# A change to a kernel

A Trainium2 kernel in Tile for eight cores. Each change is traced through the code before it is run; then its result is given, and at the end why.

## The inputs

From the reference program:

~~~python
D_MODEL = 1024
BATCH = 1
SEQ = 1024
DEPTH = 1
POOL_WINDOWS = (2, 4, 8, 16)
POOL_GROUP = D_MODEL // 8
POOL_WIDTH = POOL_GROUP * len(POOL_WINDOWS)
N_HEADS = 8
HEAD_DIM = 64
ATTN_WIDTH = N_HEADS * HEAD_DIM
KV_LATENT = 128
IDX_HEADS = 8
IDX_DIM = 64
TOPK_MAX = 256
Q_BLOCK = 128
D_FF = 4 * D_MODEL
NUM_BUCKETS = 32
MAX_DISTANCE = 128
MAX_EXACT = NUM_BUCKETS // 2
ALPHA = (2 * DEPTH) ** 0.25
BETA = (8 * DEPTH) ** -0.25
LN_EPS = 1e-5
MIX_WIDTH = POOL_WIDTH + ATTN_WIDTH
SPLIT_SIZES = (POOL_WIDTH, ATTN_WIDTH, KV_LATENT, IDX_HEADS * IDX_DIM, IDX_DIM, IDX_HEADS)
D_IN = sum(SPLIT_SIZES)
SPLIT_POINTS = tuple(int(v) for v in np.cumsum(SPLIT_SIZES)[:-1])
kernel_name = "hymba_pool_dsa_deepnorm_trunk"
_drawn_inputs = setup_float32
def setup_float32(seed: int = 0) -> dict:
    key = jax.random.key(0)
    ks = jax.random.split(key, 20)
    def nrm(k, shape, scale):
        return jax.random.normal(k, shape, jnp.float32) * scale
    L = DEPTH
    return {
        "x": nrm(ks[0], (BATCH, SEQ, D_MODEL), 1.0),
        "emb_ln_g": 1.0 + nrm(ks[1], (D_MODEL,), 0.02),
        "emb_ln_b": nrm(ks[2], (D_MODEL,), 0.02),
        "rel_bias": nrm(ks[3], (NUM_BUCKETS, N_HEADS), 0.5),
        "w_in": nrm(ks[4], (L, D_MODEL, D_IN), D_MODEL ** -0.5),
        "pool_w": nrm(ks[5], (L, len(POOL_WINDOWS), POOL_GROUP, POOL_GROUP), POOL_GROUP ** -0.5),
        "pool_scale": 1.0 + nrm(ks[6], (L, POOL_WIDTH), 0.02),
        "kv_norm_g": 1.0 + nrm(ks[7], (L, KV_LATENT), 0.02),
        "w_uk": nrm(ks[8], (L, KV_LATENT, N_HEADS, HEAD_DIM), KV_LATENT ** -0.5),
        "w_uv": nrm(ks[9], (L, KV_LATENT, N_HEADS, HEAD_DIM), KV_LATENT ** -0.5 * BETA),
        "w_o": nrm(ks[10], (L, MIX_WIDTH, D_MODEL), MIX_WIDTH ** -0.5 * BETA),
        "ln1_g": 1.0 + nrm(ks[11], (L, D_MODEL), 0.02),
        "ln1_b": nrm(ks[12], (L, D_MODEL), 0.02),
        "w_up": nrm(ks[13], (L, D_MODEL, D_FF), D_MODEL ** -0.5),
        "w_down": nrm(ks[14], (L, D_FF, D_MODEL), D_FF ** -0.5 * BETA),
        "ln2_g": 1.0 + nrm(ks[15], (L, D_MODEL), 0.02),
        "ln2_b": nrm(ks[16], (L, D_MODEL), 0.02),
    }
def setup_float32(seed=0):
    import zlib
    import numpy as np
    out = dict(_drawn_inputs(seed))
    spreads = {}
    factors = {'emb_ln_b': 2.691,
     'rel_bias': 6.246,
     'pool_scale': 8.0,
     'kv_norm_g': 8.0,
     'ln1_g': 2.713,
     'ln1_b': 2.799,
     'ln2_g': 2.853,
     'ln2_b': 2.857}
    for name, (base, spread) in spreads.items():
        noise = np.random.default_rng([zlib.crc32(name.encode()), seed]).standard_normal(out[name].shape)
        drawn = base * np.exp(spread * noise) if base else spread * noise
        out[name] = __import__('jax').numpy.asarray(drawn.astype(out[name].dtype))
    for name, factor in factors.items():
        out[name] = (out[name] * factor).astype(out[name].dtype)
    return out
def setup_inputs():
    return {k: jnp.asarray(v).astype(jnp.bfloat16) for k, v in setup_float32(0).items()}
~~~

## The kernel

This version passes the check below. Lines that stand in the diff are not repeated here, as marked.

~~~python
import math
from statistics import NormalDist
import numpy as np
import concourse.bass as bass
from concourse import mybir
from concourse.libnrt import PhysicalAddress
from concourse.replica_groups import get_dma_mask_from_physical, logical_to_physical_core_id
BF = mybir.dt.bfloat16
F16 = mybir.dt.float16
F32 = mybir.dt.float32
F32R = mybir.dt.float32r
AF = mybir.ActivationFunctionType
OP = mybir.AluOpType
NEG = -1.0e30
ALPHA = 2.0 ** 0.25
EPS = 1e-5
DAMP = (1.0, 0.8, 0.6, 0.4, 0.3, 0.3)
# ... lines 18 to 29 stand in the diff
                z = NormalDist().inv_cdf(1.0 - min(256.0 / n, 1.0 - 0.2 / n))
                t[r, q, 1] = z
                t[r, q, 8 : 8 + NIT] = np.array(DAMP) / (n * max(NormalDist().pdf(z), 0.15))
            t[r, q, 2] = 0.0 if n > 256 else -2.0e29
# ... lines 34 to 44 stand in the diff
    for g, w in enumerate((2, 4, 8, 16)):
        for t in range(16):
            c[0, 0, g, t] = w / min(t + 1, w)
    return c.reshape(8, 1, 64)
def _bucket_onehot():
    oh = np.zeros((32, 2048), np.float32)
    for j in range(2048):
        n = max(1023 - j, 0)
        if n < 16:
            b = n
        else:
            v = np.log(np.float32(n) / np.float32(16)) / np.float32(math.log(8.0)) * np.float32(16)
            b = min(16 + int(v), 31)
        oh[b, j] = 1.0
    return oh
def _bf16(a):
    import ml_dtypes
    return np.asarray(a, np.float32).astype(ml_dtypes.bfloat16)
def kernel(tc, ins, outs):
    nc = tc.nc
    out = outs[0]
    V, S, G, T = nc.vector, nc.scalar, nc.gpsimd, nc.tensor
    cr_d = nc.inline_tensor(_const_rows(), name="constr")
# ... lines 68 to 80 stand in the diff
            dma.ins,
            trig.ins.name,
            mybir.DependencyInfo(mybir.DependencyClass.Sync, mybir.DependencyReason.DATA),
            reason="bulk load issued after the send",
        )
    with tc.sbuf_pool(name="cst", bufs=1) as cp, tc.sbuf_pool(name="ring", bufs=12) as rp, tc.psum_pool(
        name="ps", bufs=1
    ) as pp, tc.manual_schedule():
        def mm_bank(shape, dt=F32):
            return pp.tile(shape, dt, name="mmb", tag="mm", bufs=4)
        def sc_bank(shape, dt=F32):
            return pp.tile(shape, dt, name="scb", tag="sc", bufs=2)
        def acc_bank():
            return pp.tile([128, 512], F32, name="accb", tag="acc", bufs=2)
        def ring(shape, dt, name):
            return rp.tile(shape, dt, name=name, tag="ring", bufs=12)
# ... lines 97 to 105 stand in the diff
        nc.scalar.dma_start(out=gcb[:, 1, :], in_=ins["emb_ln_b"][:].rearrange("(k p) -> p k", p=128), allow_slow_non_contiguous=True)
        wi = ins["w_in"][0].rearrange("(k p) n -> p k n", p=128)
        w_ik = cp.tile([128, 8, 136], BF, name="w_ik")
        w_c = cp.tile([128, 8, 128], BF, name="w_c")
        w_iq = ring([128, 8, 512], BF, "w_iq")
        relb = cp.tile([32, 8], BF, name="relb")
        ohtab = ring([128, 2, 2048], BF, "ohtab")
        oh, tab_s = ohtab[0:32, 0, :], ohtab[0:8, 1, :]
        nc.sync.dma_start(out=relb[:], in_=ins["rel_bias"][:, :])
        nc.sync.dma_start(out=oh, in_=oh_d[:, :])
        nc.sync.dma_start(out=w_ik[:, :, 64:136], in_=wi[:, :, 1664:1736])
        nc.sync.dma_start(out=w_c[:], in_=wi[:, :, 1024:1152])
        nc.sync.dma_start(out=w_iq[:], in_=wi[:, :, 1152:1664])
        kvg = cp.tile([128, 1], BF, name="kvg")
        nc.sync.dma_start(out=kvg[:], in_=ins["kv_norm_g"][0].rearrange("(p o) -> p o", o=1))
        nc.sync.dma_start(out=cbt[:], in_=cb_d[:, :])
        cr = cp.tile([128, 16], F32, name="cr")
        nc.gpsimd.dma_start(out=cr[:], in_=cr_d[bass.ds(pid, 1), :, :].rearrange("a p c -> p (a c)"))
        corr = cp.tile([128, 64], F32, name="corr")
        nc.gpsimd.dma_start(out=corr[:], in_=corr_d[bass.ds(pid, 1), 0, :].partition_broadcast(128))
        idf = cf[:, 0:128]
        mhalf = cf[:, 136:137]
# ... lines 128 to 135 stand in the diff
                T.matmul(d[:], wz[:, 0:128], (wz if src is None else src)[:, 0:512], start=True, stop=True)
        warm(12)
        kpi = cp.tile([128, 1024], F16, name="kpi", tag="p2", bufs=4)
        G.iota(kpi[:], [[1, 1024]], base=0, channel_multiplier=0, allow_small_or_imprecise_dtypes=True)
        gcol = cp.tile([128, 2, 8], F32, name="gcol")
        G.tensor_copy(gcol[:], gcb[:])
        def rstd(mv, tagn, eps):
            ve = small("ve" + tagn)
            V.tensor_scalar(out=ve[:], in0=mv[:, 1:2], scalar1=eps, scalar2=None, op0=OP.add)
            rs = small("rs" + tagn)
            G.tensor_tensor(out=rs[:], in0=ve[:], in1=mhalf, op=OP.pow)
            return rs
        st0 = cp.tile([128, 2, 6], F32, name="st0")
        for j in range(2):
            V.bn_stats(st0[:, j, :], x[:, j * 512 : (j + 1) * 512])
        mv0 = small("mv0", 2)
        V.bn_aggr(mv0[:], st0[:].rearrange("p a b -> p (a b)"))
# ... lines 153 to 163 stand in the diff
            V.tensor_scalar(
                out=xn[:, j * 512 : j * 512 + 512],
                in0=x[:, j * 512 : j * 512 + 512],
                scalar1=mv0[:, 0:1],
                scalar2=rs0[:],
                op0=OP.subtract,
                op1=OP.mult,
            )
        causal(0)
        tabp = [acc_bank(), acc_bank(), sc_bank([128, 512]), sc_bank([128, 512])]
        for j in range(2):
            pt = mm_bank([128, 4, 128])
            for k in range(4):
                T.transpose(pt[:, k, :], xn[:, (4 * j + k) * 128 : (4 * j + k + 1) * 128], idf)
            for t in (2 * j, 2 * j + 1):
                T.matmul(tabp[t][0:8, :], relb[:], oh[:, t * 512 : (t + 1) * 512], start=True, stop=True)
            warm(4)
            for k in range(4):
                kk = 4 * j + k
                if k == 3:
                    S.activation(xt[:, kk, :], pt[:, k, :], AF.Identity, bias=gcol[:, 1, kk : kk + 1], scale=gcol[:, 0, kk : kk + 1])
                else:
                    V.tensor_scalar(
                        out=xt[:, kk, :], in0=pt[:, k, :], scalar1=gcol[:, 0, kk : kk + 1], scalar2=gcol[:, 1, kk : kk + 1], op0=OP.mult, op1=OP.add
                    )
            S.copy(xTh[:, 4 * j : 4 * j + 4, :], xt[:, 4 * j : 4 * j + 4, :])
            (G if j == 0 else V).tensor_tensor(
                out=xTl[:, 4 * j : 4 * j + 4, :], in0=xt[:, 4 * j : 4 * j + 4, :], in1=xTh[:, 4 * j : 4 * j + 4, :], op=OP.subtract
            )
# ... lines 193 to 203 stand in the diff
            T.matmul(pik[:], w_ik[:, k, 0:128], xTh[:, k, :], start=(k == 0), stop=False)
        for k in range(8):
            T.matmul(pik[:], w_ik[:, k, 0:128], xTl[:, k, :], start=False, stop=(k == 7))
        for k in range(8):
            T.matmul(pc[:], xTh[:, k, :], w_c[:, k, :], start=(k == 0), stop=(k == 7))
        S.copy(agA[:], pik[:])
        with tc.collective(replica_groups=grp, shared_outs=[allA, allC[:]], sems=2) as cc:
            rA, rC = cc.sems
            incA = cc.remote_dma_broadcast_einops(allA, agA[:], remote_sem=rA, repeat="R p f -> S p R f")
            csq = cp.tile([128, 128], F32, name="csq")
            css = small("css")
            S.activation(csq[:], pc[:], AF.Square, accum_out=css[:])
            cve = small("cve")
            V.tensor_scalar(out=cve[:], in0=css[:], scalar1=1.0 / 128, scalar2=EPS, op0=OP.mult, op1=OP.add)
            crs = small("crs")
# ... lines 219 to 237 stand in the diff
                    g = 2 * g2 + gg
                    for k in range(8):
                        lw = w_iq[:, k, g * 128 : (g + 1) * 128]
                        T.matmul(pq[:, gg, :], lw, xTh[:, k, :], start=(k == 0), stop=False)
                        T.matmul(pq[:, gg, :], lw, xTl[:, k, :], start=False, stop=(k == 7))
                    if g == 0:
# ... lines 244 to 259 stand in the diff
        nc.sync.dma_start(out=w_uk[:], in_=ins["w_uk"][0].rearrange("c h d -> c (h d)"))
        w_u = ring([128, 8, 512], BF, "w_u")
# ... lines 262 to 270 stand in the diff
        psc = cp.tile([128, 4], BF, name="psc")
        nc.sync.dma_start(out=psc[:], in_=ins["pool_scale"][0].rearrange("(g p) -> p g", p=128), allow_slow_non_contiguous=True)
        w_uv = cp.tile([128, 512], BF, name="w_uv")
        nc.sync.dma_start(out=w_uv[:], in_=ins["w_uv"][0].rearrange("c h d -> c (h d)"))
# ... lines 275 to 304 stand in the diff
        for g in range(4):
            T.transpose(pw[:, g, :], w_uk[:, g * 128 : (g + 1) * 128], idb)
        S.copy(wukT[:], pw[:])
        qT = cp.tile([128, 4, 128], BF, name="qT")
        pq = mm_bank([128, 4, 128])
        for g in range(4):
# ... lines 311 to 351 stand in the diff
        G.tensor_scalar(out=slk[:], in0=cr[:, 8 : 8 + NIT], scalar1=ssd[:], scalar2=0.0, op0=OP.mult, op1=OP.add)
        off = small("off", NIT)
        G.tensor_scalar(out=off[:], in0=slk[:], scalar1=-251.5, scalar2=0.0, op0=OP.mult, op1=OP.add)
        junk = cp.tile([128, 1024], BF, name="junk", tag="h2", bufs=2)
        def count(th):
            cnt = cp.tile([128, 1], F32, name="cnt", bufs=2)
            V.tensor_scalar(out=junk[:], in0=ssb[:], scalar1=th[:], scalar2=0.0, op0=OP.is_ge, op1=OP.add, accum_out=cnt[:])
            return cnt
        cnt = count(th)
        for i in range(NIT):
            base = cp.tile([128, 1], F32, name="base", bufs=2)
            G.tensor_tensor(out=base[:], in0=th[:], in1=off[:, i : i + 1], op=OP.add)
            th = cp.tile([128, 1], F32, name="th", bufs=2)
# ... lines 365 to 371 stand in the diff
        jj = small("jj")
        V.tensor_scalar(out=jj[:], in0=cnt[:], scalar1=-1.0, scalar2=255.0, op0=OP.mult, op1=OP.add)
        V.tensor_scalar(out=jj[:], in0=jj[:], scalar1=0.0, scalar2=7.0, op0=OP.max, op1=OP.min)
        pick = small("pick", 8)
        thr = small("thr")
# ... lines 377 to 414 stand in the diff
        for j in range(2):
            wt = ring([128, 4, 1024], BF, "w_o%d" % j)
            nc.sync.dma_start(out=wt[:], in_=ins["w_o"][0].rearrange("(k p) n -> p k n", p=128)[:, 4 * j : 4 * j + 4, :])
            w_o.append(wt)
        wu = []
        for f in range(8):
            wt = ring([128, 8, 512], BF, "up%d" % f)
            d = nc.sync.dma_start(out=wt[:], in_=ins["w_up"][0].rearrange("(k p) n -> p k n", p=128)[:, :, f * 512 : (f + 1) * 512])
            if f == 0:
                gate(d, trig["U"])
            wu.append(wt)
        mixT = cp.tile([128, 8, 128], BF, name="mixT")
        mix = [acc_bank() for _ in range(2)]
        for k in range(8):
            mo = mix[k // 4][:, (k % 4) * 128 : (k % 4) * 128 + 128]
            T.matmul(mo, xTh[:, k, :], idb, start=(k % 4 == 0), stop=False)
            T.matmul(mo, xTl[:, k, :], idb, start=False, stop=False)
        def wo(k):
            for n in range(2):
                T.matmul(mix[n][:], mixT[:, k, :], w_o[k // 4][:, k % 4, n * 512 : n * 512 + 512], start=False, stop=(k == 7))
        def pool_out():
            po = mm_bank([128, 4, 128])
            for g in range(4):
                T.matmul(po[:, g, :], pwt[:, g, :], pooled[:, g, :], start=True, stop=True)
            for g in range(4):
                S.activation(mixT[:, g, :], po[:, g, :], AF.Copy, scale=pscf[:, g : g + 1])
        oT = cp.tile([128, 8, 128], BF, name="oT")
# ... lines 442 to 532 stand in the diff
            nc.sync.dma_start(out=wt[:], in_=ins["w_down"][0].rearrange("(f p) n -> p f n", p=128)[:, 4 * f : 4 * f + 4, :])
            wd.append(wt)
            if f == 1:
                gb = {}
                for nme in ("ln2_g", "ln2_b"):
                    gb[nme] = cp.tile([128, 1024], BF, name=nme)
                    nc.sync.dma_start(out=gb[nme][:], in_=ins[nme][0].partition_broadcast(128))
        def acc_stats(acc, tagn):
            st = cp.tile([128, 2, 6], F32, name="st" + tagn)
            for j in range(2):
                V.bn_stats(st[:, j, :], acc[j][:])
            mv = small("mv" + tagn, 2)
            V.bn_aggr(mv[:], st[:].rearrange("p a b -> p (a b)"))
            rs = rstd(mv, tagn, EPS / ALPHA**2)
            nmr = small("nmr" + tagn)
            V.scalar_tensor_tensor(out=nmr[:], in0=mv[:, 0:1], scalar=-1.0, in1=rs[:], op0=OP.mult, op1=OP.mult)
            return mv, rs, nmr
        mv1, rs1, nmr1 = acc_stats(mix, "1")
        x1n = cp.tile([128, 1024], BF, name="x1n", tag="h2", bufs=2)
        x1T = cp.tile([128, 8, 128], BF, name="x1T")
        V.tensor_scalar(out=x1n[:, 0:512], in0=mix[0][:], scalar1=mv1[:, 0:1], scalar2=rs1[:], op0=OP.subtract, op1=OP.mult)
        S.activation(x1n[:, 512:1024], mix[1][:], AF.Identity, bias=nmr1[:], scale=rs1[:])
        for j in range(2):
            pt = mm_bank([128, 4, 128], BF)
            for k in range(4):
                T.transpose(pt[:, k, :], x1n[:, (4 * j + k) * 128 : (4 * j + k + 1) * 128], idb)
            for k in range(4):
                kk = 4 * j + k
                if k % 2 == 0:
                    V.tensor_scalar(out=x1T[:, kk, :], in0=pt[:, k, :], scalar1=g1c[:, 0, kk : kk + 1], scalar2=g1c[:, 1, kk : kk + 1], op0=OP.mult, op1=OP.add)
                else:
                    S.activation(x1T[:, kk, :], pt[:, k, :], AF.Identity, bias=g1c[:, 1, kk : kk + 1], scale=g1c[:, 0, kk : kk + 1])
        hT = cp.tile([128, 32, 128], BF, name="hT")
        for f4 in range(8):
            ph = mm_bank([128, 4, 128])
            for f in range(4):
                for k in range(8):
                    T.matmul(ph[:, f, :], wu[f4][:, k, f * 128 : f * 128 + 128], x1T[:, k, :], start=(k == 0), stop=(k == 7))
            hr = cp.tile([128, 4, 128], F32, name="hr", tag="p2", bufs=4)
            S.activation(hr[:], ph[:], AF.Relu, scale=ALPHA**-0.5)
            V.tensor_tensor(out=hT[:, f4 * 4 : f4 * 4 + 4, :], in0=hr[:], in1=hr[:], op=OP.mult)
        acc = [acc_bank() for _ in range(2)]
        for k in range(8):
            T.matmul(acc[k // 4][:, (k % 4) * 128 : (k % 4) * 128 + 128], x1T[:, k, :], idb, start=(k % 4 == 0), stop=False)
        for f0, n in [(f0, n) for f0 in range(0, 32, 8) for n in range(2)]:
            for f in range(f0, f0 + 8):
                T.matmul(acc[n][:], hT[:, f, :], wd[f // 4][:, f % 4, n * 512 : n * 512 + 512], start=False, stop=(f == 31))
        ev = [ring([128, 8, 512], BF, "every%d" % j) for j in range(2)]
        for e in ev:
# ... lines 582 to 588 stand in the diff
        V.tensor_tensor(out=y[:, 512:1024], in0=y[:, 512:1024], in1=gb["ln2_g"][:, 512:1024], op=OP.mult)
        V.tensor_tensor(out=ob[:, 512:1024], in0=y[:, 512:1024], in1=gb["ln2_b"][:, 512:1024], op=OP.add)
        with tc.collective(replica_groups=grp, shared_outs=[e[:] for e in ev], sems=2) as cc:
            for arm in tc.SwitchCoreId([mybir.EngineType.Pool], n=256):
                me = arm.logical % 8
                dst = PhysicalAddress.from_phys(logical_to_physical_core_id(arm.logical % 128 - me, arm.node_id_4), node_id=arm.pa.node_id)
                if me:
                    for j in range(2):
                        cc.remote_dma(
                            ev[j][:, me, :],
                            ob[:, j * 512 : j * 512 + 512],
                            remote_sem=cc.sems[j],
                            pid=dst.pnc,
                            routing_id=dst.rid,
                            dma_engine_mask=get_dma_mask_from_physical(arm.pa.phys, dst.phys),
                        )
                else:
                    cc.wait_entry_barrier(synchronizes=[e[:] for e in ev])
                    for j in range(2):
                        total = 0
                        for r in range(1, 8):
                            src = logical_to_physical_core_id(arm.logical % 128 + r, arm.node_id_4)
                            total += get_dma_mask_from_physical(src, arm.pa.phys).bit_count()
# ... lines 612 to 618 stand in the diff
~~~

## The check

Each version is built for the chip and then run in the instruction-level simulator with its race detector on. The run must end, and the outputs must be finite and agree with the reference within bounds. A version can fail by a data race, a semaphore race, a deadlock, NaN or inf, wrong values, a read of memory that it has not written, or a refusal by the build. The simulator fills memory that was never written with NaN and refuses most reads of bytes that still belong to an earlier tile. Tile gives a tile its slot at its first write; tiles of one tag take their slots in the order in which the code first writes them, while other ready work may be reordered; a deadlock over slots is found when the kernel is built. The race detector takes semaphore waits and drains, with what follows from them, as order. Queue order serves between TensorE's matmuls and transposes, except in the row-tile case below; on another engine it does not order a compute instruction's write after an earlier compute instruction's read, whatever the distance. It also counts as data races, when nothing orders them, two engines on one PSUM bank and 32-partition quadrant, reads included; two matmuls from different row tiles of one tiling mode into one bank and quadrant; and two Pool instructions in which different Q7 cores both read or both write the same 16 partitions, the cores being counted from each operand's start partition. A wait on an engine's compute instruction covers its earlier compute instructions. Most reads of SBUF or PSUM bytes last written under another tensor's name are refused, padding included.

## Change 1, to the kernel above

~~~diff
--- before.py
+++ after.py
@@ -18,12 +18,12 @@
 NIT = len(DAMP)
 BIG = 3.0e38
 def input_shard_spec():
-    return {"x": (None, ("core_a", "core_b", "hbm"), None)}
+    return {}
 def _const_rows():
     t = np.zeros((8, 128, 16), np.float32)
     for r in range(8):
         for q in range(128):
-            pos = 128 * r + q
+            pos = 512 * (q // 64) + 64 * r + q % 64
             n = pos + 1
             t[r, q, 0] = pos
             if n > 256:
@@ -34,11 +34,16 @@
             t[r, q, 3] = 0.0 if r == 0 else 1.0
     return t
 def _const_f32():
-    t = np.zeros((128, 138), np.float32)
+    t = np.zeros((128, 522), np.float32)
     t[:, 0:128] = np.eye(128)
     t[:, 128:136] = np.arange(8)
     t[:, 136] = -0.5
     t[:, 137] = 0.5
+    for q in range(128):
+        for hf in range(2):
+            t[q, 138 + hf * 128 + hf * 64 + q % 64] = 1.0
+    t[0:64, 394:458] = 1.0
+    t[64:128, 458:522] = 1.0
     return t
 def _pool_corr():
     c = np.ones((8, 1, 4, 16), np.float32)
@@ -68,13 +73,16 @@
     cf_d = nc.inline_tensor(_const_f32(), name="constf")
     corr_d = nc.inline_tensor(_pool_corr(), name="pcorr")
     oh_d = nc.inline_tensor(_bf16(_bucket_onehot()), name="bucketonehot")
-    cb = np.zeros((128, 256), np.float32)
+    cb = np.zeros((128, 512), np.float32)
     cb[:, 0:128] = np.eye(128)
     for q in range(128):
-        cb[q, 128 + 127 - q] = 1.0
+        cb[q, 128 + 64 * (q // 64) + 63 - q % 64] = 1.0
+        cb[q, 256 + 128 * (q // 64) + q % 64] = 1.0
+        cb[q, 256 + 128 * (q // 64) + 64 + q % 64] = 1.0
     cb_d = nc.inline_tensor(_bf16(cb), name="constb")
     tab_d = nc.dram_tensor("bias_tab", [8, 2048], BF)
     pid = nc.gpsimd.partition_id()
+    pid_s = nc.sync.partition_id()
     grp = [list(range(8))]
     def gate(dma, trig):
         tc.add_manual_dep(
@@ -97,9 +105,10 @@
         def small(name, n=1):
             return cp.tile([128, n], F32, name=name)
         x = cp.tile([128, 1024], BF, name="x", tag="xob")
-        nc.sync.dma_start(out=x[:], in_=ins["x"][0, :, :])
-        cf = cp.tile([128, 138], F32, name="cf")
-        cbt = cp.tile([128, 256], BF, name="cbt")
+        for hf in range(2):
+            nc.sync.dma_start(out=x[hf * 64 : hf * 64 + 64, :], in_=ins["x"][0, bass.ds(pid_s * 64 + hf * 512, 64), :])
+        cf = cp.tile([128, 522], F32, name="cf")
+        cbt = cp.tile([128, 512], BF, name="cbt")
         nc.scalar.dma_start(out=cf[:], in_=cf_d[:, :])
         gcb = cp.tile([128, 2, 8], BF, name="gcb")
         nc.scalar.dma_start(out=gcb[:, 0, :], in_=ins["emb_ln_g"][:].rearrange("(k p) -> p k", p=128), allow_slow_non_contiguous=True)
@@ -128,8 +137,13 @@
         half = cf[:, 137:138]
         idb = cbt[:, 0:128]
         flip = cbt[:, 128:256]
+        dup = cbt[:, 256:512]
+        dsel = cf[:, 138:394].rearrange("p (h r) -> p h r", h=2)
+        bones = cf[:, 394:522]
+        iqD = cp.tile([128, 4, 2, 128], F32R, name="iqD")
         wz = cp.tile([128, 512], BF, name="wz")
         V.memset(wz[:], 0.0)
+        V.memset(iqD[:].bitcast(F32), 0.0)
         def warm(n, src=None):
             d = mm_bank([128, 512])
             for _ in range(n):
@@ -153,11 +167,13 @@
         rs0 = rstd(mv0, "0", EPS)
         G.tensor_copy(w_ik[:, :, 0:64], w_ik[:, :, 64:128])
         cmask = cp.tile([128, 1024], BF, name="cmask")
+        ssb = cp.tile([128, 1024], F32, name="ssb")
+        G.memset(ssb[0:64, 512:1024], NEG)
         def causal(j):
             sl_ = slice(j * 512, j * 512 + 512)
             G.tensor_scalar(out=cmask[:, sl_], in0=kpi[:, sl_], scalar1=cr[:, 0:1], scalar2=NEG, op0=OP.is_gt, op1=OP.mult)
-        xn = cp.tile([128, 1024], F32, name="xn", tag="big4k", bufs=3)
-        xt = cp.tile([128, 8, 128], F32, name="xt", tag="big4k", bufs=3)
+        xn = cp.tile([128, 1024], F32, name="xn", tag="big4k", bufs=2)
+        xt = cp.tile([128, 8, 128], F32, name="xt", tag="big4k", bufs=2)
         xTh = cp.tile([128, 8, 128], BF, name="xTh")
         xTl = cp.tile([128, 8, 128], BF, name="xTl")
         for j in range(2):
@@ -193,11 +209,11 @@
         causal(1)
         agA = cp.tile([128, 128], F32R, name="agA")
         agC = cp.tile([128, 128], BF, name="agC")
-        agU = cp.tile([128, 64], BF, name="agU")
+        agU = cp.tile([128, 128], BF, name="agU")
         ad = ring([128, 2, 8, 128], F32R, "allA_diag")
         allA, diag = ad[:, 0, :, :], ad[:, 1, :, :]
         allC = cp.tile([128, 8, 128], BF, name="allC")
-        allU = cp.tile([128, 8, 64], BF, name="allU")
+        allU = cp.tile([128, 8, 128], BF, name="allU")
         pik = mm_bank([128, 128])
         pc = mm_bank([128, 128])
         for k in range(8):
@@ -219,19 +235,19 @@
             G.tensor_tensor(out=crs[:], in0=cve[:], in1=mhalf, op=OP.pow)
             cn = cp.tile([128, 128], F32, name="cn")
             V.tensor_scalar(out=cn[:], in0=pc[:], scalar1=crs[:], scalar2=None, op0=OP.mult)
-            piw = mm_bank([128, 8])
-            for k in range(8):
-                T.matmul(piw[:], xTh[:, k, :], w_ik[:, k, 128:136], start=(k == 0), stop=False)
-            for k in range(8):
-                T.matmul(piw[:], xTl[:, k, :], w_ik[:, k, 128:136], start=False, stop=(k == 7))
-            aiw = small("aiw", 8)
-            siw = small("siw", 8)
-            S.activation(aiw[:], piw[:], AF.Abs)
-            S.activation(siw[:], piw[:], AF.Sign)
+            piw = mm_bank([128, 2, 4, 2])
+            for hf in range(2):
+                po_ = piw[:, hf, :, :].rearrange("p a b -> p (a b)")
+                for j, src in enumerate((xTh, xTl)):
+                    for k in range(8):
+                        lw = src[:, k, hf * 64 : hf * 64 + 64].unsqueeze(1).to_broadcast([128, 2, 64])
+                        T.matmul(po_, lw, w_ik[:, k, 128:136], start=(j == 0 and k == 0), stop=(j == 1 and k == 7))
+            wrow = cp.tile([128, 2, 4], F32, name="wrow")
+            for e in range(2):
+                S.copy(wrow[e * 64 : e * 64 + 64, :, :], piw[e * 64 : e * 64 + 64, :, :, e])
             for t in range(4):
                 S.copy(tab_s[:, t * 512 : (t + 1) * 512], tabp[t][0:8, :])
             nc.sync.dma_start(out=tab_d[:, :], in_=tab_s)
-            iqT = cp.tile([128, 4, 128], F32R, name="iqT")
             for g2 in range(2):
                 pq = mm_bank([128, 2, 128])
                 for gg in range(2):
@@ -244,16 +260,20 @@
                         pct = mm_bank([128, 128])
                         T.transpose(pct[:], cn[:], idf)
                         V.tensor_scalar(out=agC[:], in0=pct[:], scalar1=kvg[:], scalar2=None, op0=OP.mult)
-                if g2 == 0:
-                    S.copy(iqT[:, 2 * g2 : 2 * g2 + 2, :], pq[:])
-                else:
-                    V.tensor_copy(iqT[:, 2 * g2 : 2 * g2 + 2, :], pq[:])
+                for e in range(2):
+                    io = iqD[e * 64 : e * 64 + 64, 2 * g2 : 2 * g2 + 2, :, e * 64 : e * 64 + 64]
+                    pi = pq[e * 64 : e * 64 + 64, :, :].rearrange("p g (h t) -> p g h t", h=2)
+                    if e == 0:
+                        S.copy(io, pi)
+                    else:
+                        V.tensor_copy(io, pi)
             incC = cc.remote_dma_broadcast_einops(allC[:], agC[:], remote_sem=rC, repeat="R p f -> S p R f")
             trigC = cc.last_trigger
             cc.wait_inc(rA, incA, acquire=[allA])
             cc.wait_inc(rC, incC, acquire=[allC[:]])
-        for h in range(8):
-            G.tensor_scalar(out=diag[:, h, :], in0=idf, scalar1=siw[:, h : h + 1], scalar2=0.0, op0=OP.mult, op1=OP.add)
+        for p in range(4):
+            for hf in range(2):
+                G.tensor_scalar(out=diag[:, 2 * p + hf, :], in0=dsel[:, hf, :], scalar1=wrow[:, hf, p : p + 1], scalar2=0.0, op0=OP.mult, op1=OP.add)
         w_q = ring([128, 8, 512], BF, "w_q")
         gate(nc.sync.dma_start(out=w_q[:], in_=wi[:, :, 512:1024]), trigC)
         w_uk = cp.tile([128, 512], BF, name="w_uk")
@@ -262,9 +282,14 @@
         nc.sync.dma_start(out=w_u[:], in_=wi[:, :, 0:512])
         tbase = tab_d[:, :]
         biasT = []
-        for g in range(2):
-            bt = ring([128, 4, 1024], BF, "bias%d" % g)
-            nc.gpsimd.dma_start(out=bt[:], in_=bass.AP(tbase.tensor, 896 + g * 4 * 2048 - pid * 128, [[1, 128], [2048, 4], [1, 1024]]))
+        for hf in range(2):
+            n = 512 * (hf + 1)
+            bt = ring([128, 4, n], BF, "bias%d" % hf)
+            for e in range(2):
+                nc.gpsimd.dma_start(
+                    out=bt[e * 64 : e * 64 + 64, :, :],
+                    in_=bass.AP(tbase.tensor, 960 - hf * 512 + e * 2048 - pid * 64, [[1, 64], [4096, 4], [1, n]]),
+                )
             biasT.append(bt)
         pwt = cp.tile([128, 4, 128], BF, name="pwt")
         nc.sync.dma_start(out=pwt[:], in_=ins["pool_w"][0].rearrange("g c d -> c g d"))
@@ -275,30 +300,33 @@
         g1b = cp.tile([128, 2, 8], BF, name="g1b")
         nc.sync.dma_start(out=g1b[:, 0, :], in_=ins["ln1_g"][0].rearrange("(k p) -> p k", p=128), allow_slow_non_contiguous=True)
         nc.sync.dma_start(out=g1b[:, 1, :], in_=ins["ln1_b"][0].rearrange("(k p) -> p k", p=128), allow_slow_non_contiguous=True)
+        ikey = allA.rearrange("p s (h t) -> p h s t", h=2)
+        ckey = allC[:].rearrange("p s (h t) -> p h s t", h=2)
         score = [sc_bank([128, 512]) for _ in range(2)]
-        units = [(hf, h) for hf in range(2) for h in range(8)]
+        units = [(0, p, hf) for p in range(4) for hf in range(2)] + [(1, p, 1) for p in range(4)]
+        NU = len(units)
         rls = {}
         sst = cp.tile([128, 2, 6], F32, name="sst")
-        ssb = cp.tile([128, 1024], F32, name="ssb", tag="big4k", bufs=3)
-        for i in range(0, len(units) + 2, 2):
+        for i in range(0, NU + 2, 2):
             for e in range(2):
-                if i < len(units):
-                    hf, h = units[i + e]
+                if i < NU:
+                    kh, p, hf = units[i + e]
                     pd = mm_bank([128, 512])
-                    T.matmul(pd[:], iqT[e * 64 : e * 64 + 64, h // 2, :], allA[e * 64 : e * 64 + 64, 4 * hf : 4 * hf + 4, :], start=True, stop=True)
+                    T.matmul(pd[:], iqD[:, p, hf, :], ikey[:, kh, :, :], start=True, stop=True)
                     rl = cp.tile([128, 512], F32R, name="rl", tag="p2", bufs=4)
-                    if e == 0 or i == 12:
-                        S.activation(rl[:], pd[:], AF.Relu, scale=aiw[:, h : h + 1])
+                    if e == 0 or i == 10:
+                        S.activation(rl[:], pd[:], AF.Relu)
                     else:
-                        V.tensor_scalar(out=rl[:], in0=pd[:], scalar1=aiw[:, h : h + 1], scalar2=0.0, op0=OP.mult, op1=OP.max)
+                        V.tensor_scalar(out=rl[:], in0=pd[:], scalar1=0.0, scalar2=None, op0=OP.max)
                     rls[i + e] = rl
             for e in range(2):
                 if i >= 2:
-                    hf, h = units[i - 2 + e]
-                    T.matmul(score[hf][:], diag[:, h, :], rls.pop(i - 2 + e)[:], start=(h == 0), stop=(h == 7))
+                    kh, p, hf = units[i - 2 + e]
+                    T.matmul(score[kh][:], diag[:, 2 * p + hf, :], rls.pop(i - 2 + e)[:], start=(i - 2 + e in (0, 8)), stop=(i - 2 + e in (7, 11)))
+            if i == 8:
+                V.bn_stats(sst[:, 0, :], score[0][:])
             if i == 10:
-                V.bn_stats(sst[:, 0, :], score[0][:])
-            if i == 12:
+                G.tensor_copy(sst[0:64, 1, :], sst[0:64, 0, :])
                 V.tensor_tensor(out=ssb[:, 0:512], in0=score[0][:], in1=cmask[:, 0:512], op=OP.add)
         wukT = cp.tile([128, 4, 128], BF, name="wukT")
         pw = mm_bank([128, 4, 128], BF)
@@ -311,41 +339,43 @@
             for k in range(8):
                 T.matmul(pq[:, g, :], w_q[:, k, g * 128 : (g + 1) * 128], xTh[:, k, :], start=(k == 0), stop=(k == 7))
         S.copy(qT[:], pq[:])
-        qlT = cp.tile([128, 8, 128], BF, name="qlT")
+        qlT = cp.tile([128, 4, 2, 2, 64], BF, name="qlT")
         pls = [mm_bank([128, 4, 128]) for _ in range(2)]
         for h in range(8):
             pb = (h % 2) * 64
             T.matmul(pls[h % 2][:, h // 2, :], wukT[pb : pb + 64, h // 2, :], qT[pb : pb + 64, h // 2, :], start=True, stop=True)
         for e in range(2):
-            S.mul(qlT[:].rearrange("p (g e) n -> p e g n", e=2)[:, e, :, :], pls[e][:], 0.125)
-        uext = cp.tile([128, 4, 144], BF, name="uext")
+            S.mul(qlT[:, :, :, e, :], pls[e][:].rearrange("p g (h t) -> p g h t", h=2), 0.125)
+        uext = cp.tile([128, 4, 2, 80], BF, name="uext")
         pu = mm_bank([128, 4, 128])
         for g in range(4):
             for k in range(8):
                 T.matmul(pu[:, g, :], w_u[:, k, g * 128 : (g + 1) * 128], xTh[:, k, :], start=(k == 0), stop=(k == 7))
-        S.copy(uext[:, :, 16:144], pu[:])
-        Ls = [ring([128, 2, 1024], F32, "L%d" % i) for i in range(4)]
-        def logits(h):
-            for hf in range(2):
+        S.copy(uext[:, :, :, 16:80], pu[:].rearrange("p g (h t) -> p g h t", h=2))
+        Ls = [ring([128, 1536], F32, "L%d" % i) for i in range(4)]
+        def Lu(p, hf):
+            return Ls[p][:, 512:1536] if hf else Ls[p][:, 0:512]
+        def logits(p, hf):
+            for kh in range(hf + 1):
                 pl = mm_bank([128, 512])
-                T.matmul(pl[:], qlT[:, h, :], allC[:, 4 * hf : 4 * hf + 4, :], start=True, stop=False)
-                bt = biasT[h // 4]
-                T.matmul(pl[:], flip, bt[:, h % 4, hf * 512 : hf * 512 + 512], start=False, stop=True)
-                S.copy(Ls[h // 2][:, h % 2, hf * 512 : hf * 512 + 512], pl[:])
+                T.matmul(pl[:], qlT[:, p, hf, :, :].rearrange("p e t -> p (e t)"), ckey[:, kh, :, :], start=True, stop=False)
+                T.matmul(pl[:], flip, biasT[hf][:, p, kh * 512 : kh * 512 + 512], start=False, stop=True)
+                S.copy(Lu(p, hf)[:, kh * 512 : kh * 512 + 512], pl[:])
         trig = {}
         def tails():
-            G.tensor_copy(agU[:].rearrange("p (g t) -> p g t", g=4), uext[:, :, 128:144])
+            for hf in range(2):
+                G.tensor_copy(agU[:, hf * 64 : hf * 64 + 64].rearrange("p (g t) -> p g t", g=4), uext[:, :, hf, 64:80])
             with tc.collective(replica_groups=grp, shared_outs=[allU[:]], sems=1) as cc:
                 (rU,) = cc.sems
                 incU = cc.remote_dma_broadcast_einops(allU[:], agU[:], remote_sem=rU, repeat="R p f -> S p R f")
                 trig["U"] = cc.last_trigger
                 cc.wait_inc(rU, incU, acquire=[allU[:]])
-        V.bn_stats(sst[:, 1, :], score[1][:])
+        V.bn_stats(sst[64:128, 1, :], score[1][64:128, :])
         smv = small("smv", 2)
         V.bn_aggr(smv[:], sst[:].rearrange("p a b -> p (a b)"))
         ssd = small("ssd")
         G.tensor_tensor(out=ssd[:], in0=smv[:, 1:2], in1=half, op=OP.pow)
-        V.tensor_tensor(out=ssb[:, 512:1024], in0=score[1][:], in1=cmask[:, 512:1024], op=OP.add)
+        V.tensor_tensor(out=ssb[64:128, 512:1024], in0=score[1][64:128, :], in1=cmask[64:128, 512:1024], op=OP.add)
         th = cp.tile([128, 1], F32, name="th", bufs=2)
         V.scalar_tensor_tensor(out=th[:], in0=cr[:, 1:2], scalar=ssd[:], in1=smv[:, 0:1], op0=OP.mult, op1=OP.add)
         slk = small("slk", NIT)
@@ -365,7 +395,7 @@
             V.tensor_scalar(out=th[:], in0=cnt[:], scalar1=slk[:, i : i + 1], scalar2=base[:], op0=OP.mult, op1=OP.add)
             cnt = count(th)
         tails()
-        below = cp.tile([128, 1024], F32, name="below", tag="big4k", bufs=3)
+        below = cp.tile([128, 1024], F32, name="below", tag="big4k", bufs=2)
         V.scalar_tensor_tensor(out=below[:], in0=junk[:], scalar=NEG, in1=ssb[:], op0=OP.mult, op1=OP.add)
         m8 = small("m8", 8)
         V.max(m8[:], below[:])
@@ -377,38 +407,49 @@
         V.scalar_tensor_tensor(out=pick[:], in0=cf[:, 128:136], scalar=jj[:], in1=m8[:], op0=OP.is_equal, op1=OP.mult, accum_out=thr[:])
         V.tensor_scalar(out=thr[:], in0=thr[:], scalar1=cr[:, 2:3], scalar2=-2.0e29, op0=OP.add, op1=OP.max)
         nm = cp.tile([128, 1024], BF, name="nm", tag="h2", bufs=2)
-        V.tensor_scalar(out=nm[:], in0=ssb[:], scalar1=thr[:], scalar2=NEG, op0=OP.is_lt, op1=OP.mult)
-        for h in range(4):
-            logits(h)
+        for kh in range(2):
+            V.tensor_scalar(out=nm[:, kh * 512 : kh * 512 + 512], in0=ssb[:, kh * 512 : kh * 512 + 512], scalar1=thr[:], scalar2=NEG, op0=OP.is_lt, op1=OP.mult)
+        order = [(0, 0), (1, 0), (0, 1), (1, 1), (2, 0), (2, 1), (3, 0), (3, 1)]
+        for p, hf in order[0:4]:
+            logits(p, hf)
         cnat = cp.tile([128, 8, 128], BF, name="cnat")
         pt = mm_bank([128, 8, 128], BF)
         for k in range(8):
-            T.transpose(pt[:, k, :], allC[:, k, :], idb)
+            T.transpose(pt[:, k, :], ckey[:, k // 4, 2 * (k % 4) : 2 * (k % 4) + 2, :], idb)
         S.copy(cnat[:], pt[:])
-        for h in range(4, 8):
-            logits(h)
+        for p, hf in order[4:8]:
+            logits(p, hf)
+        nme = sc_bank([128, 512])
+        T.matmul(nme[:], dup[:, 0:128], nm[:, 0:512], start=True, stop=True)
+        nml = cp.tile([128, 1024], BF, name="nml")
+        pn = [mm_bank([128, 512]) for _ in range(2)]
+        for kh in range(2):
+            T.matmul(pn[kh][:], dup[:, 128:256], nm[:, kh * 512 : kh * 512 + 512], start=True, stop=True)
+            S.copy(nml[:, kh * 512 : kh * 512 + 512], pn[kh][:])
+        nmeS = cp.tile([128, 512], BF, name="nmeS")
+        S.copy(nmeS[:], nme[:])
         uflat = allU[:].rearrange("p s c -> p (s c)")
-        G.tensor_copy(
-            uext[:, :, 0:16],
-            uflat[:, bass.ds(((pid + 7) % 8) * 64, 64)].rearrange("p (g t) -> p g t", g=4),
-        )
-        G.tensor_scalar(out=uext[:, :, 0:16], in0=uext[:, :, 0:16], scalar1=cr[:, 3:4], scalar2=0.0, op0=OP.mult, op1=OP.add)
-        wsr = cp.tile([128, 2, 4, 144], F32, name="wsum")
+        for hf in range(2):
+            so = ((pid + 7) % 8) * 128
+            if hf:
+                so = so + ((pid + 7) // 8) * 64
+            G.tensor_copy(uext[:, :, hf, 0:16], uflat[:, bass.ds(so, 64)].rearrange("p (g t) -> p g t", g=4))
+        G.tensor_scalar(out=uext[:, :, 0, 0:16], in0=uext[:, :, 0, 0:16], scalar1=cr[:, 3:4], scalar2=0.0, op0=OP.mult, op1=OP.add)
+        wsr = cp.tile([128, 2, 4, 2, 80], F32, name="wsum")
         pooled = cp.tile([128, 4, 128], BF, name="pooled")
-        pf = cp.tile([128, 128], F32, name="pf")
+        pf = cp.tile([128, 2, 64], F32, name="pf")
         pscf = small("pscf", 4)
         G.tensor_scalar(out=pscf[:], in0=psc[:], scalar1=1.0 / ALPHA, scalar2=0.0, op0=OP.mult, op1=OP.add)
         cur = uext
         for g, w in enumerate((2, 4, 8, 16)):
             sft = w // 2
-            nxt = wsr[:, g % 2, :, :]
+            nxt = wsr[:, g % 2, :, :, :]
             lo = w - 1
-            G.tensor_tensor(out=nxt[:, g:4, lo:144], in0=cur[:, g:4, lo:144], in1=cur[:, g:4, lo - sft : 144 - sft], op=OP.add)
+            G.tensor_tensor(out=nxt[:, g:4, :, lo:80], in0=cur[:, g:4, :, lo:80], in1=cur[:, g:4, :, lo - sft : 80 - sft], op=OP.add)
             cur = nxt
-            G.tensor_tensor(out=pf[:, 0:16], in0=nxt[:, g, 16:32], in1=corr[:, g * 16 : g * 16 + 16], op=OP.mult)
-            G.tensor_copy(pf[:, 16:128], nxt[:, g, 32:144])
-            G.tensor_scalar(out=pf[:], in0=pf[:], scalar1=1.0 / w, scalar2=0.0, op0=OP.mult, op1=OP.add)
-            G.tensor_tensor(out=pooled[:, g, :], in0=pf[:], in1=uext[:, g, 16:144], op=OP.subtract)
+            G.tensor_scalar(out=pf[:], in0=nxt[:, g, :, 16:80], scalar1=1.0 / w, scalar2=0.0, op0=OP.mult, op1=OP.add)
+            G.tensor_tensor(out=pf[:, 0, 0:16], in0=pf[:, 0, 0:16], in1=corr[:, g * 16 : g * 16 + 16], op=OP.mult)
+            G.tensor_tensor(out=pooled[:, g, :].rearrange("p (h t) -> p h t", h=2), in0=pf[:], in1=uext[:, g, :, 16:80], op=OP.subtract)
         g1c = cp.tile([128, 2, 8], F32, name="g1c")
         G.tensor_copy(g1c[:], g1b[:])
         w_o = []
@@ -442,91 +483,98 @@
         ssum = small("ssum", 8)
         nmx = small("nmx", 8)
         rsum = small("rsum", 8)
-        prs, pts, ptss, pos = {}, {}, {}, {}
-        def smax(h):
-            V.tensor_tensor_reduce(
-                out=Ls[h // 2][:, h % 2, :], in0=Ls[h // 2][:, h % 2, :], in1=nm[:], scale=-1.0, scalar=BIG, op0=OP.add, op1=OP.min, accum_out=nmx[:, h : h + 1]
-            )
-        def sexp(h):
+        prs, pts, ptss, pos, pms, rss, rps = {}, {}, {}, {}, {}, {}, {}
+        def smax(u):
+            p, hf = order[u]
+            msk = nml[:] if hf else (nme[:] if u == 0 else nmeS[:])
+            V.tensor_tensor_reduce(out=Lu(p, hf), in0=Lu(p, hf), in1=msk, scale=-1.0, scalar=BIG, op0=OP.add, op1=OP.min, accum_out=nmx[:, u : u + 1])
+        def sexp(u):
+            p, hf = order[u]
             pr = cp.tile([128, 1024], BF, name="pr", bufs=3)
-            S.activation(pr[:], Ls[h // 2][:, h % 2, :], AF.Exp, bias=nmx[:, h : h + 1], scale=-1.0, accum_out=ssum[:, h : h + 1])
-            prs[h] = pr
-        def strn(h):
+            S.activation(pr[:, 0 : 512 * (hf + 1)], Lu(p, hf), AF.Exp, bias=nmx[:, u : u + 1], scale=-1.0, accum_out=ssum[:, u : u + 1])
+            prs[u] = pr
+        def strn(u):
+            hf = order[u][1]
             pt = mm_bank([128, 8, 128], BF)
-            for s in range(8):
-                T.transpose(pt[:, s, :], prs[h][:, s * 128 : s * 128 + 128], idb)
-            pts[h] = pt
-        def scopy(h):
+            for s in range(4 * (hf + 1)):
+                T.transpose(pt[:, s, :], prs[u][:, s * 128 : s * 128 + 128], idb)
+            pts[u] = pt
+        def scopy(u):
+            n = 4 * (order[u][1] + 1)
             ptS = cp.tile([128, 8, 128], BF, name="ptS", bufs=2)
-            V.tensor_copy(ptS[:], pts[h][:])
-            ptss[h] = ptS
-        def spv(h):
+            V.tensor_copy(ptS[:, 0:n, :], pts[u][:, 0:n, :])
+            ptss[u] = ptS
+        def spv(u):
+            n = 4 * (order[u][1] + 1)
             po = sc_bank([128, 128])
-            for s in range(8):
-                T.matmul(po[:], cnat[:, s, :], ptss[h][:, s, :], start=(s == 0), stop=(s == 7))
-            pos[h] = po
-        def sot(h):
-            S.copy(oT[:, h, :], pos[h][:])
+            for s in range(n):
+                T.matmul(po[:], cnat[:, s, :], ptss[u][:, s, :], start=(s == 0), stop=(s == n - 1))
+            pos[u] = po
+        def sot(u):
+            S.copy(oT[:, u, :], pos[u][:])
+        rdv = cp.tile([128, 8, 128], F32, name="rdv")
+        def srec(u):
+            V.reciprocal(rsum[:, u : u + 1], ssum[:, u : u + 1])
+            G.tensor_scalar(out=rdv[:, u, :], in0=dsel[:, order[u][1], :], scalar1=rsum[:, u : u + 1], scalar2=1.0 / ALPHA, op0=OP.mult, op1=OP.mult)
+        def post_r(p):
+            rp = mm_bank([128, 128])
+            for hf in range(2):
+                T.matmul(rp[:], bones, rdv[:, order.index((p, hf)), :], start=(hf == 0), stop=(hf == 1))
+            rs = cp.tile([128, 128], F32, name="rsb", bufs=2)
+            S.copy(rs[:], rp[:])
+            rss[p] = rs
         def post_uv(p):
-            h = 2 * p
-            V.reciprocal(rsum[:, h : h + 2], ssum[:, h : h + 2])
-            G.tensor_scalar(out=rsum[:, h : h + 2], in0=rsum[:, h : h + 2], scalar1=1.0 / ALPHA, scalar2=0.0, op0=OP.mult, op1=OP.add)
-            pa = mm_bank([128, 128])
+            pm = mm_bank([128, 128])
             for e in range(2):
-                T.matmul(pa[:, e * 64 : e * 64 + 64], oT[:, h + e, :], w_uv[:, (h + e) * 64 : (h + e) * 64 + 64], start=True, stop=True)
-            pas[p] = pa
-        def post_an(p):
-            h = 2 * p
-            an = cp.tile([128, 128], BF, name="an", bufs=2)
-            for e in range(2):
-                S.activation(an[:, e * 64 : e * 64 + 64], pas[p][:, e * 64 : e * 64 + 64], AF.Copy, scale=rsum[:, h + e : h + e + 1])
-            ans[p] = an
-        def post_tr(p):
-            pt = mm_bank([128, 128], BF)
-            T.transpose(pt[:], ans[p][:], idb)
-            ptb[p] = pt
+                for hf in range(2):
+                    h = 2 * p + e
+                    T.matmul(
+                        pm[e * 64 : e * 64 + 64, hf * 64 : hf * 64 + 64],
+                        w_uv[:, h * 64 : h * 64 + 64],
+                        oT[:, order.index((p, hf)), e * 64 : e * 64 + 64],
+                        start=True,
+                        stop=True,
+                    )
+            pms[p] = pm
         def post_wo(p):
-            V.tensor_copy(mixT[:, 4 + p, :], ptb[p][:])
+            V.tensor_tensor(out=mixT[:, 4 + p, :], in0=pms[p][:], in1=rss[p][:], op=OP.mult)
             wo(4 + p)
-        warm(10, junk)
+        warm(6, junk)
         smax(0)
         smax(1)
         smax(2)
         sexp(0)
         sexp(1)
         strn(0)
-        pas, ans, ptb = {}, {}, {}
-        for i in range(8 + 5):
+        for i in range(8 + 4):
             if i < 8:
                 scopy(i)
+                srec(i)
             if i + 3 < 8:
                 smax(i + 3)
             if 1 <= i <= 8:
                 sot(i - 1)
-            p_an = (i - 3) // 2
-            if i % 2 == 1 and 0 <= p_an < 4:
-                post_an(p_an)
             if i + 2 < 8:
                 sexp(i + 2)
             if i + 1 < 8:
                 strn(i + 1)
-            if i % 2 == 1 and 0 <= p_an < 4:
-                post_tr(p_an)
+            for p in range(4):
+                last = order.index((p, 1))
+                if i == last + 1:
+                    post_r(p)
+                if i == last + 2:
+                    post_uv(p)
             if i < 8:
                 spv(i)
-            p_uv = (i - 2) // 2
-            if i % 2 == 0 and 0 <= p_uv < 4:
-                post_uv(p_uv)
             if i == 2:
                 pool_out()
             if 3 <= i < 7:
                 wo(i - 3)
             if i < 3:
                 warm(1)
-            p_wo = (i - 4) // 2
-            if i % 2 == 0 and 0 <= p_wo < 4:
-                post_wo(p_wo)
-        warm(12)
+            for p in range(4):
+                if i == order.index((p, 1)) + 3:
+                    post_wo(p)
         wd = []
         for f in range(8):
             wt = ring([128, 4, 1024], BF, "dn%d" % f)
@@ -582,7 +630,7 @@
             G.memset(e[:], 0.0)
         mv2, rs2, nmr2 = acc_stats(acc, "2")
         ob = cp.tile([128, 1024], BF, name="ob", tag="xob")
-        y = cp.tile([128, 1024], F32, name="y", tag="big4k", bufs=3)
+        y = cp.tile([128, 1024], F32, name="y", tag="big4k", bufs=2)
         S.activation(y[:, 512:1024], acc[1][:], AF.Identity, bias=nmr2[:], scale=rs2[:])
         V.scalar_tensor_tensor(out=y[:, 0:512], in0=acc[0][:], scalar=mv2[:, 0:1], in1=gb["ln2_g"][:, 0:512], op0=OP.subtract, op1=OP.mult)
         V.scalar_tensor_tensor(out=ob[:, 0:512], in0=y[:, 0:512], scalar=rs2[:], in1=gb["ln2_b"][:, 0:512], op0=OP.mult, op1=OP.add)
@@ -612,7 +660,11 @@
                         cc.wait_inc(cc.sems[j], total, acquire=[ev[j][:]])
         for j in range(2):
             sl_ = slice(j * 512, j * 512 + 512)
-            (nc.sync if j == 0 else nc.scalar).dma_start(out=out[0, 0:128, sl_], in_=ob[:, sl_])
+            for hf in range(2):
+                (nc.sync if hf == 0 else nc.scalar).dma_start(out=out[0, hf * 512 : hf * 512 + 64, sl_], in_=ob[hf * 64 : hf * 64 + 64, sl_])
         for j in range(2):
             sl_ = slice(j * 512, j * 512 + 512)
-            (nc.sync if j == 0 else nc.scalar).dma_start(out=out[0, 128:1024, sl_].rearrange("(r p) d -> p r d", p=128), in_=ev[j][:, 1:8, :])
+            for hf in range(2):
+                (nc.sync if hf == 0 else nc.scalar).dma_start(
+                    out=out[0, hf * 512 + 64 : hf * 512 + 512, sl_].rearrange("(r p) d -> p r d", p=64), in_=ev[j][hf * 64 : hf * 64 + 64, 1:8, :]
+                )
~~~

### Trace

1. Hunks in order.
- Shard spec emptied; `pos` becomes `512 * (q // 64) + 64 * r + q % 64`.
- `cf` grows to 522 columns (`dsel`, `bones`); `cbt` to 512 (block `flip`, `dup`).
- `pid_s` added; `x` loaded in two 64-row DMAs.
- `iqD` [128,4,2,128] F32R with a memset; `iqT` removed.
- `ssb` leaves `big4k` (3 to 2 slots) and its corner is memset.
- `agU`, `allU` widened; `piw`, `wrow`, `diag` rebuilt.
- Bias becomes four DMAs into `bias0` (n=512) and `bias1` (n=1024).
- Score units 16 to 12; `sst` and `ssb` by halves.
- `qlT`, `uext`, `Ls`, `logits`, mask duplication (`nme`, `nml`, `nmeS`).
- Pool windows over two 64-row halves.
- Softmax loop by (p, hf) with `rdv`, `post_r`, `post_uv`, `post_wo`; the last `warm(12)` removed.
- Output DMAs split by half.

2. Input and output rows. `bass.ds(pid_s * 64 + hf * 512, 64)` peaks at 448+512+64 = 1024, in bounds of the now unsharded x. On output, `ev[j][hf*64:..., 1:8]` goes to rows `hf*512+64` onward with r = me-1, p = 64. Row q of core me is 512*(q//64)+64*me+q%64, which agrees with `pos`. Closed.

3. Head weights. The lhsT `to_broadcast([128, 2, 64])` gives 128 columns, so token t of half hf appears on partitions t and 64+t. `wrow` takes column `e` on partitions e*64.., so it holds head 2p+e. The two hf groups lie in one bank, but each closes before the next starts; the second start clears bits, not data, as the Trainium skill's page on PSUM states. Both copies are ScalarE. Closed.

4. `iqD`. The memset covers all bytes under the tensor's own name through `bitcast(F32)`; the copies then fill block (e rows, e columns). S reads partitions 0-63 of `pq` and V 64-127: different quadrants of one bank, which the Trainium skill's PSUM page allows. `pi` and `io` are both [64,2,2,64]. Does the F32-typed memset upset an F32R matmul operand at build? Zero has the same bits in either type, and no printed line shows a refusal. This remains a small risk.

5. Score product. Output m=(e,t) sums over partitions of block e only, the rest being zero; the duplicated key columns in `w_ik` put the same keys on both halves. `ikey[:, kh]` orders columns s then t, so the key is 512*kh+64*s+t, matching `kpi`. `diag` maps (e,t) to row hf*64+t with weight w; relu(d)*w equals the former sign times relu(|w|d). Closed.

6. Score loop by hand, NU=12, i=0..12. At i=2 units 0,1 accumulate with start at 0. At i=8 units 6,7, stop at 7, then `bn_stats` of score[0]. At i=10 units 8,9, start at 8, then the `sst` copy and the first half of `ssb`. At i=12 units 10,11, stop at 11. Score[1] rows 0-63 receive only zeros from `diag`, and are not read: later lines use `score[1][64:128, :]`. `sst[0:64,1]` comes from G and `sst[64:128,1]` from V, so `bn_aggr` reads only written bytes. `ssb[0:64,512:1024]` comes from the Pool memset. Every `count` read is covered. These Pool operands start at partition 0, so no Q7 core mismatch arises. Closed.

7. Bias table. Partition e*64+q', key j reads 960-512hf-64pid+q'+j. `flip` sends q'=63-t to row t, giving 1023-pos+j, as `_bucket_onehot` expects. Highest index is 448+63+1023 = 1534; lowest is 448-448 = 0. Head offset e*2048+p*4096 is head 2p+e. Closed.

8. Masks. `dup[:,0:128]` copies rows 0-63 to both output halves, and `dup[:,128:256]` rows 64-127. All `nm` values are 0 or the finite NEG, so no 0*inf appears. `nme` is read by S (`nmeS`) and by V (`smax(0)`) in one bank. Is that an unordered read pair? Tile serializes a same-bank pair of two engines within a tensor, so no. `smax(0)` has one PSUM input, `Lu` being SBUF. Closed.

9. Pool halo. For pid=0: so = 7*128, plus (7//8)*64 = 0 for hf=1, which is core 7, half 0, rows 496-511: correct. For pid=3: 2*128+64 is core 2's second half. The largest end is 960+64 = 1024. The first half on core 0 is zeroed by `cr[:, 3:4]`. Windows: lo=1,3,7,15 read from 0,1,3,7, each already written. `corr` falls on hf=0 alone, where core 0 has positions 0-15. Operands have three free dimensions. Closed.

10. PV and normalising. `order.index((p,1))` is 2,3,5,7. `post_r` runs at 3,4,6,8; `post_uv` at 4,5,7,9; `post_wo` at 5,6,8,10, all inside range(12). `srec(last)` and `sot(last)` precede their users. `bones` sums `rdv` within block e, so `rsb[(e,d), hf*64+t]` is 1/(sum*ALPHA) for head 2p+e. `pm` has M=64 at output partitions 0 or 64 and K=128: column tiles of one row tile, all single-shot. `mixT` columns are hf*64+t, the local row. The multiply has one PSUM input. Closed.

11. mm slots (4). From i=3: pt4, rp0, pt5, pm0, rp1, pt6, pm1, pt7, rp2, pm2, rp3, pm3. Each needs any one free slot: for pt7, pm0 is freed by `post_wo(0)` at i=5; for pm2, pt6 is read by `scopy(6)`; for rp3, pm1 is freed at i=6; for pm3, pt7 is read at i=7. sc: `nme` follows score[0], last read at i=10 of the score loop; po1 can follow `nme` after `smax(0)`; later each po is freed by `sot` one trip on. `rsb` with 2 buffers: rp2 at i=6 follows the read at i=5. Does the T queue waiting on `rdv` loop back? `rdv` sits on G behind pooling, which needs no later T work. Closed.

12. Ring and big4k. Ring order stays ohtab, w_iq, ad, w_q, w_u, bias0, bias1, L0-L3, w_o, up, dn, every; 12 slots of 8192 bytes. `up6` waits on L0, freed at u=2, which needs nothing from the sync queue. big4k: `below` follows xn and y follows xt, each written before read.

13. Space. The growth is roughly 13.5 KB per partition. The visible tiles total roughly 203 KB plus small ones, against about 208 KiB, and the margin exceeds 5 KiB.

14. Keys for values. `ckey[:, k//4, 2*(k%4):+2, :]` transposes 128 keys in the order of the logits columns; hf=0 uses s=0..3 and reads only the written half of `pr` and `ptS`. The three-dimensional transpose operand holds 128 elements; the builder's shape test is not printed.

15. Weighing. Indices, slots and ordering close everywhere. What remains is build acceptance of the F32 memset and of multi-dimensional weight patterns. The riskiest new access is the shared `nme` bank, closed by Tile's same-bank ordering of `S.copy(nmeS[:], nme[:])` and `smax(0)`. The forecast is a pass.

Verdict before the run: it passes the check (chance of passing: 77 in 100).

### Result

The version was refused by the build.

~~~text
AssertionError: matmul: the stationary operand (lhsT) lowers to [[1024, 128], [0, 2], [1, 64]], which must be a [K, M] pattern with exactly one free dimension (got 3 dims including the partition dim); slice or rearrange lhsT so its free dims merge (the compiler back end: "RHS AP can only have one free dimension")
~~~

## Trying a fix

The message refuses a stationary operand of [[1024, 128], [0, 2], [1, 64]]. The 1024 is the row of `xTh` or `xTl` (8 * 128), the 64 columns are one half, and [0, 2] comes from `unsqueeze(1).to_broadcast([128, 2, 64])` in `lw`, the line that set it off. A zero step cannot merge with the 64, so two free dimensions remain. Each half needs its plain 64 columns as weights, once per output partition block, as `post_uv` already does. The same slip stands in the `cnat` transposes, where out = in.T @ identity makes the data stationary: `ckey[:, k // 4, ...]` lowers to [128, 2], [1, 64]. Keys can first be laid out contiguously. A copy into `ck` keeps the full-width transposes and key order; tag `p2` gives it a 2048-byte slot.

~~~diff
--- before.py
+++ after.py
@@ -238,9 +238,10 @@
             piw = mm_bank([128, 2, 4, 2])
             for hf in range(2):
-                po_ = piw[:, hf, :, :].rearrange("p a b -> p (a b)")
-                for j, src in enumerate((xTh, xTl)):
-                    for k in range(8):
-                        lw = src[:, k, hf * 64 : hf * 64 + 64].unsqueeze(1).to_broadcast([128, 2, 64])
-                        T.matmul(po_, lw, w_ik[:, k, 128:136], start=(j == 0 and k == 0), stop=(j == 1 and k == 7))
+                for e in range(2):
+                    po_ = piw[e * 64 : e * 64 + 64, hf, :, :].rearrange("p a b -> p (a b)")
+                    for j, src in enumerate((xTh, xTl)):
+                        for k in range(8):
+                            lw = src[:, k, hf * 64 : hf * 64 + 64]
+                            T.matmul(po_, lw, w_ik[:, k, 128:136], start=(j == 0 and k == 0), stop=(j == 1 and k == 7))
             wrow = cp.tile([128, 2, 4], F32, name="wrow")
             for e in range(2):
@@ -413,8 +414,10 @@
         for p, hf in order[0:4]:
             logits(p, hf)
+        ck = cp.tile([128, 2, 8, 64], BF, name="ck", tag="p2", bufs=4)
+        V.tensor_copy(ck[:], ckey)
         cnat = cp.tile([128, 8, 128], BF, name="cnat")
         pt = mm_bank([128, 8, 128], BF)
         for k in range(8):
-            T.transpose(pt[:, k, :], ckey[:, k // 4, 2 * (k % 4) : 2 * (k % 4) + 2, :], idb)
+            T.transpose(pt[:, k, :], ck[:, k // 4, 2 * (k % 4) : 2 * (k % 4) + 2, :].rearrange("p s t -> p (s t)"), idb)
         S.copy(cnat[:], pt[:])
         for p, hf in order[4:8]:
~~~

Both stationary operands now have one free dimension. The four `piw` groups close one after another, and the two partition blocks are different quadrants, so no start flag harms a partial sum. `ck` follows the `rl` tiles in `p2` and is free before `hr`, adding no SBUF bytes and no cyclic wait. What remains is whatever the refusal hid: the `bitcast(F32)` memset of `iqD`, the space total, and the run itself. These keep the chance moderate. Chance of passing: 72 in 100.

The patched version passed the check.

The run confirms that the patched version builds and passes; it was not run on a chip. The patch cures the fault for the check. It keeps the change, but spends 64 matmuls on `piw` where the change had 32, and adds a VectorE copy of `allC` into `ck` before the `cnat` transposes. Both hunks were run together and the message came from the first site, so that the transposes would also have been refused is not proven.

## Why change 1 failed

The rule comes from the message: a lhsT, as it puts it, must be a [K, M] pattern with exactly one free dimension once its free dims have been merged; [0, 2] does not merge with the [1, 64] inside it here, since its step does not equal the inner step times the inner count. The kernel before the change was safe because it passed `xTh[:, k, :]`, `xTl[:, k, :]` and `allC[:, k, :]`, each one contiguous run of 128 elements.

On a chip. The build refuses this version, so no program exists and nothing reaches a chip.

The trace in hindsight. Step 3 is wrong to close on "The lhsT `to_broadcast([128, 2, 64])` gives 128 columns". It checked the column count and the token mapping, and assumed that any pattern of 128 elements can be a stationary operand.

Step 14 noted the "three-dimensional transpose operand" and passed on. It should have derived its steps and seen that the input is the stationary side. By contrast, `qlT[:, p, hf, :, :]` has steps 64 over 1 with inner count 64 and merges; `ikey` and the `ckey` slices in `logits` are moving operands. The patched version passed with all three as they stand.

Step 15 named "multi-dimensional weight patterns" as a remaining risk, yet ranked the `nme` bank first. Its other build risk, the F32 memset of `iqD`, was unfounded: the patched version keeps that line and builds.

Step 13 claims a margin above 5 KiB but leaves the small tiles out of its total. Its growth figure, about 13.5 KB, recounts correctly. That the patched version builds shows that the space suffices, not how much is left.

Step 9 gives a wrong bound, without consequence. The base 896 occurs only on core 0, where `(pid + 7) // 8` is 0, so the term of 64 is never added to it. The largest end that a core reads is 896 + 64 = 960, not 1024, and it lies within the 1024 columns of `uflat`.

To carry over. When a change slices, broadcasts or permutes a matmul's lhsT or a transpose's input, write its [step, count] pairs and check that all free dims merge into one; 128 elements in total is not enough.
